# A change to a kernel

A Trainium2 kernel in raw Bass. Each change is traced through the code before it is run; then its result is given, and at the end why.

## The inputs

From the reference program:

~~~python
D_MODEL = 1024
BATCH = 1
SEQ = 1024
DEPTH = 1
DEC_BATCH = 8
DEC_SEQ = 1
PAST_LEN = 1024
PAGE_SIZE = 128
HEAD_DIM = 64
H_A = 8
KV_A = 2
G_A = H_A // KV_A
H_B = 8
WINDOW_A = 128
DILATIONS = ((128, 1), (512, 4), (2048, 16))
WINDOW_B = 2048
BLOCK = 128
BAND = 128
ROT_DIM = HEAD_DIM // 4
ROPE_THETA = 500000.0
Q_A = H_A * HEAD_DIM
K_A = KV_A * HEAD_DIM
Q_B = H_B * HEAD_DIM
D_MIX = Q_A + Q_B
D_IN = Q_A + 2 * K_A + 3 * Q_B
SPLITS = (Q_A, Q_A + K_A, Q_A + 2 * K_A, Q_A + 2 * K_A + Q_B, Q_A + 2 * K_A + 2 * Q_B)
PEER_HEADS = 8
PEER_QDIM = 256
N_KEYS = 128
N_EXPERTS = N_KEYS * N_KEYS
PEER_TOPK = 16
PEER_CHUNK = 128
EPS = 1e-6
kernel_name = 'hymba_swa_sink_dilated_peer_step'
_drawn_inputs = setup_inputs
def setup_inputs(seed: int = 0) -> dict:
    key = jax.random.key(seed)
    ks = jax.random.split(key, 17)
    nrm = lambda k, shape, scale: scale * jax.random.normal(k, shape, jnp.float32)
    w_a_buf = min(WINDOW_A, PAST_LEN)
    w_b_buf = min(WINDOW_B, PAST_LEN)
    return {
        'x_prompt': nrm(ks[0], (BATCH, SEQ, D_MODEL), 1.0),
        'x_sample': nrm(ks[1], (DEC_BATCH, DEC_SEQ, D_MODEL), 1.0),
        'cache_swa_kv': nrm(ks[2], (DEPTH, DEC_BATCH, w_a_buf, 2, KV_A, HEAD_DIM), 1.0),
        'cache_dil_kv': nrm(ks[3], (DEPTH, DEC_BATCH, w_b_buf, 2, H_B, HEAD_DIM), 1.0),
        'attn_norm': 1.0 + nrm(ks[4], (DEPTH, D_MODEL), 0.02),
        'w_in': nrm(ks[5], (DEPTH, D_MODEL, D_IN), D_MODEL ** -0.5),
        'sinks': nrm(ks[6], (DEPTH, H_A), 0.5),
        'out_norm_a': 1.0 + nrm(ks[7], (DEPTH, Q_A), 0.02),
        'out_norm_b': 1.0 + nrm(ks[8], (DEPTH, Q_B), 0.02),
        'w_out': nrm(ks[9], (DEPTH, D_MIX, D_MODEL), D_MIX ** -0.5),
        'ffn_norm': 1.0 + nrm(ks[10], (DEPTH, D_MODEL), 0.02),
        'peer_w_q': nrm(ks[11], (DEPTH, D_MODEL, PEER_HEADS * PEER_QDIM), D_MODEL ** -0.5),
        'peer_sub_keys': nrm(ks[12], (DEPTH, PEER_HEADS, 2, N_KEYS, PEER_QDIM // 2), (PEER_QDIM // 2) ** -0.5),
        'peer_u': nrm(ks[13], (DEPTH, N_EXPERTS, D_MODEL), D_MODEL ** -0.5),
        'peer_v': nrm(ks[14], (DEPTH, N_EXPERTS, D_MODEL), PEER_HEADS ** -0.5),
        'final_norm': 1.0 + nrm(ks[15], (D_MODEL,), 0.02),
    }
def setup_inputs(seed=0):
    import zlib
    import numpy as np
    out = dict(_drawn_inputs(seed))
    spreads = {}
    factors = {'sinks': 6.324,
     'out_norm_a': 10.429,
     'out_norm_b': 10.375,
     'ffn_norm': 10.481,
     'final_norm': 8.112}
    for name, (base, spread) in spreads.items():
        noise = np.random.default_rng([zlib.crc32(name.encode()), seed]).standard_normal(out[name].shape)
        drawn = base * np.exp(spread * noise) if base else spread * noise
        out[name] = jnp.asarray(drawn.astype(out[name].dtype))
    for name, factor in factors.items():
        out[name] = (out[name] * factor).astype(out[name].dtype)
    return out
~~~

## The kernel

This version passes the check below. Parts that the changes do not touch are left out, as marked.

~~~python
from contextlib import ExitStack
import concourse.bass as bass
from concourse import mybir
F32 = mybir.dt.float32
U32 = mybir.dt.uint32
I32 = mybir.dt.int32
ALU = mybir.AluOpType
ACT = mybir.ActivationFunctionType
AX_X = mybir.AxisListType.X
P = 128
D = 1024
NT = 8
NS = 8
KD = D // P
HD = 64
D_IN = 2304
HEADS = 8
# ... lines 18 to 22 left out
MAGIC = float(0x5F3759DF)
QA, KVA, QB, KB, VB_, END = 0, 512, 768, 1280, 1792, 2304
# ... lines 25 to 32 stand in the diff
LAG = 18
WIDE = 264
SC_SLOTS = 4
PLACE_IN_GROUP = {t: s for g in GROUPS for s, t in enumerate(g)}
GROUP_OF = {t: g for g, group in enumerate(GROUPS) for t in group}
IN_OF = {t: g for g, group in enumerate(IN_GROUPS) for t in group}
IN_ORDER = tuple(t for g in IN_GROUPS for t in g)
IN_0 = [("in", 0, c) for c in CHUNKS]
OUT = [[("out", g, half) for half in range(2)] for g in range(len(GROUPS))]
QUERY = [[("q", g, quarter) for quarter in range(4)] for g in range(len(GROUPS))]
W_LOADS = (
# ... lines 44 to 50 stand in the diff
    return NS if t == SAMPLE else P
def bands_of(group):
    prompt = tuple(t for t in group if t != SAMPLE)
    out = [(0, prompt)]
    if SAMPLE in group:
        out.append((len(prompt), (SAMPLE,)))
    return out
def projection_stages(g):
    items = [(c, t) for c in CHUNKS for t in IN_GROUPS[g]]
    out = []
    for i in range(len(items) + 3):
        if i < len(items):
            c, t = items[i]
            if c == "kva":
                out.append(("xg", t, 0, 0, 0.0, 1.3))
            out.append(("z", c, t, 0, 7.0 if c != "kva" else 3.8, 0.0))
        if 1 <= i <= len(items):
            c, t = items[i - 1]
            out.append(("ze", c, t, 0 if i < len(items) else 2, 0.0, 0.0 if c == "vb" else 1.6))
        if 3 <= i and items[i - 3][0] != "vb" and items[i - 3][1] != SAMPLE:
            out.append(("zv", *items[i - 3], 0, 0.0, 0.0))
        if 2 <= i <= len(items) + 1 and items[i - 2][0] != "vb" and items[i - 2][1] != SAMPLE:
            out.append(("zt", *items[i - 2], 0 if i < len(items) else 1, 1.7, 0.0))
    return out
def attention_stages(t):
    blocks = t + 1
    out = []
    if t == 0:
        for a in range(HEADS + 1):
            if a < HEADS:
                out += [("s", t, a, 0, 0.8, 0.0), ("sm", t, a, 0, 0.0, 2.0), ("se", t, a, 0, 0.0, 0.0)]
            if a:
                out += [("p", t, a - 1, 0, 1.4, 0.0), ("pe", t, a - 1, 0, 0.0, 0.0), ("v", t, a - 1, 0, 1.1, 0.0),
                        ("vd", t, a - 1, 0, 0.0, 0.6), ("vo", t, a - 1, 0, 0.0, 0.0)]
    else:
        for a in range(HEADS):
            out += [("s", t, a, 0, 0.5 + 0.22 * blocks, 0.0), ("sm", t, a, 1, 0.0, 1.2 + 0.14 * blocks),
                    ("se", t, a, 0, 0.0, 0.0), ("p", t, a, 1 if t < 4 else 2, 0.8 + 0.4 * blocks, 0.0),
                    ("pe", t, a, 1, 0.0, 0.0), ("v", t, a, 1, 0.6 + 0.28 * blocks, 0.0), ("vd", t, a, 0, 0.0, 0.6),
                    ("vo", t, a, 1, 0.0, 0.0)]
    return out + norm_stages(t)
# ... lines 92 to 94 left out
def sample_stages():
    out = [("sin", 0, 0, 0, 0.0, 2.0)]
    for r in range(NS):
        out += [("smul", r, 0, 2, 0.0, 2.6), ("smul", r, 1, 0, 0.0, 1.6)]
    out += [("ssc", 0, 0, 1, 1.5, 0.0), ("ssm", 0, 0, 1, 0.0, 2.5), ("sse", 0, 0, 1, 0.0, 0.0),
            ("ssd", 0, 0, 1, 0.0, 1.5), ("spr", 0, 0, 1, 1.5, 0.0), ("spe", 0, 0, 1, 0.0, 0.0)]
    out += [("spv", r, 0, 2, 2.2, 0.0) for r in range(NS)]
    out += [("sod", 0, 0, 1, 0.0, 2.0), ("sfo", 0, 0, 1, 1.8, 0.0), ("so", 0, 0, 1, 0.0, 1.2)]
    return out + norm_stages(SAMPLE)
# ... lines 104 to 107 left out
        after = first[i + 1] if i + 1 < len(first) else [None, None]
# ... lines 109 to 111 left out
def ranking_stages(g):
    group = GROUPS[g]
    wide = 3.3 if len(group) == 1 else 3.9
    keys = 0.4 * len(group)
    def scores(h):
        out = []
        for i in (2 * h, 2 * h + 1):
            out += [("q", g, i, 0, wide, 0.0), ("qe", g, i, 1, 0.0, 0.0), ("k", g, i, 1, keys, 0.0),
                    ("ke", g, i, 1, 0.0, 0.0)]
        return out
    def ranks(h):
        out = []
        for s, tiles in bands_of(group):
            for t in tiles:
                out += [("r0", g, h, 0, 0.0, 3.3, t), ("r1", g, h, 0, 0.0, 2.2, t)]
            out += [("r2", g, h, 0, 0.0, 1.9, tiles), ("r3", g, h, 0, 0.0, 2.0, tiles)]
        return out + [("ge", g, h, 0, 0.0, 0.0), ("gd", g, h, 1, 0.0, 0.9)]
    out = scores(0)
    for h in range(HEADS):
        one, other = ranks(h), scores(h + 1) if h + 1 < HEADS else []
        while one or other:
            if len(one) >= len(other):
                out.append(one.pop(0))
            else:
                out.append(other.pop(0))
# ... lines 137 to 153 stand in the diff
        return ("f", p)
    if p < AHEAD + NS:
        return ("s", p - AHEAD)
    if p < NT * P + NS:
# ... lines 158 to 177 left out
def times_of(s):
    kind, a, b = s[:3]
    sample = SAMPLE in (a, b) if kind in ("ze", "z") else a == SAMPLE
    n = a + 1 if kind in ("s", "sm", "se", "p", "pe", "v") else 0
    first = n == 1
    group = GROUPS[a] if kind in ("q", "qe", "k", "ke", "ge", "gd") else ()
    if kind == "z":
        return (("PE", 3.8 if a == "kva" else 7.2),)
    if kind == "ze":
        return (("ACT", 0.7),) + ((("DVE", 1.7),) if a != "vb" else ())
    if kind == "o":
        return (("PE", 7.2),)
    if kind == "r0":
        return (("DVE", 3.4),)
    return {
        "xg": (("DVE", 1.4 if a else 3.0),), "zt": (("PE", 0.5 if a == "kva" else 1.8),),
        "zv": (("ACT", 0.35 if a == "kva" else 0.65),),
        "s": (("PE", 0.8 if first else 0.6 + 0.25 * n),), "sm": (("DVE", 1.9 if first else 1.3 + 0.14 * n),),
        "se": (("ACT", 1.4 if first else 1.3 + 0.12 * n),), "p": (("PE", 0.9 if first else 0.8 + 0.4 * n),),
        "pe": (("ACT", 0.5 if first else 0.9 + 0.12 * n),), "v": (("PE", 0.7 if first else 0.7 + 0.3 * n),),
        "vd": (("DVE", 0.6),), "vo": (("ACT", 0.6),),
        "n1": (("ACT", 1.5),), "n2": (("DVE", 2.9),), "n3": (("ACT", 1.3),), "nt": (("PE", 3.3),), "ng": (("ACT", 2.4),),
        "ox": (("DVE", 1.35),), "os": (("ACT", 1.3),), "on": (("DVE", 2.9),), "oh": (("DVE", 1.4),),
        "ht": (("PE", 3.3),), "hv": (("ACT", 1.3),),
        "q": (("PE", 3.4 if len(group) == 1 else 4.0),), "qe": (("ACT", 0.36),), "k": (("PE", 0.45 * len(group)),),
        "ke": (("ACT", 0.4),), "r1": (("DVE", 2.4),), "r2": (("DVE", 2.0),), "r3": (("DVE", 2.1),),
        "ge": (("ACT", 0.3),), "gd": (("DVE", 0.9),),
        "sin": (("DVE", 2.2),), "smul": (("DVE", 2.7 if b == 0 else 1.6),), "ssc": (("PE", 1.6),),
        "ssm": (("DVE", 2.6),), "sse": (("ACT", 1.2),), "ssd": (("DVE", 1.5),), "spr": (("PE", 1.5),),
        "spe": (("ACT", 1.0),), "spv": (("PE", 2.4),), "sod": (("DVE", 2.0),), "sfo": (("PE", 1.8),),
        "so": (("DVE", 1.3),), "sx": (("DVE", 0.3), ("PE", 0.6)), "sy": (("DVE", 0.4),),
    }[kind]
def merged(queues):
    queues = [list(q) for q in queues]
    def work(q):
        return sum(time for s in q for _, time in times_of(s))
    total = [work(q) for q in queues]
# ... lines 215 to 219 left out
BASE = [s for phase in PHASES for s in merged(phase)]
AT = {s[:3] + tuple(s[6:7]): n for n, s in enumerate(BASE)}
def inputs_of(n):
    s = BASE[n]
    kind, a, b = s[:3]
    def at(*key):
# ... lines 226 to 228 left out
    def items(k, back):
        before = [m for m in range(n) if BASE[m][0] == k]
# ... lines 231 to 278 left out
def weights_of(n):
# ... lines 280 to 291 left out
    kind, g, part = W_LOADS[b][i - 1]
# ... lines 293 to 298 left out
HOP = 0.15
class Planner:
    def __init__(self):
        self.on_pe = {}
        self.order = {e: [] for e in ENGINES}
        self.free = dict.fromkeys(ENGINES, 0.0)
        self.parts = {e: [(n, i, time) for n, s in enumerate(BASE) for i, (on, time) in enumerate(times_of(s)) if on == e]
# ... lines 306 to 311 stand in the diff
        for n, s in enumerate(BASE):
            if s[0] == "r3":
# ... lines 314 to 321 left out
        self.landed, self.sent, self.dma, self.pool = {}, 0, 0.0, 0.0
        self.gathers = [(k, p) for p in range(PLACES) for k, q in (("u", pick_u(p)), ("v", pick_v(p))) if q is not None]
        self.nth = {}
        for k in "uv":
# ... lines 326 to 332 stand in the diff
        marks = [(self.given[0, 0], 0)]
        for t in ORDER[1:]:
            p = [p for p in range(PLACES) if pick_u(p) is not None and tile_of(pick_u(p)) == t][0]
# ... lines 336 to 349 stand in the diff
            ended, before, final = section_of(p), section_of(p - 1) if p else None, final_at(p)
            if e == "DVE":
# ... lines 352 to 365 left out
    def ready_stage(self, e):
        if self.base[e] == len(self.parts[e]):
            return None
        n, i, _ = self.parts[e][self.base[e]]
        if i:
            return self.part_end[n, i - 1] + HOP if (n, i - 1) in self.part_end else None
        ready = 0.0
        for m in self.inputs[n]:
            key = (m, len(times_of(BASE[m])) - 1)
            if key not in self.part_end:
                return None
            ready = max(ready, self.part_end[key] + HOP)
        m = self.weights[n]
        if m is not None:
            if (m, 0) not in self.part_end:
                return None
            ready = max(ready, self.part_end[m, 0] + 9.0)
# ... lines 383 to 386 left out
    def ready_pick(self, e):
        while self.pick[e] < len(self.picks[e]):
            kind, p, _ = self.picks[e][self.pick[e]]
# ... lines 390 to 434 left out
        for kind, q, time in self.picks[e][self.pick[e]:self.pick[e] + 40]:
# ... lines 436 to 441 left out
        for n, i, time in self.parts[e][self.base[e]:self.base[e] + 12]:
# ... lines 443 to 445 left out
    def send(self):
# ... lines 447 to 449 left out
        ready = self.pool
        if k == "u":
# ... lines 452 to 454 left out
            key = (n, len(times_of(BASE[n])) - 1)
            if key not in self.part_end:
                return False
            ready = max(ready, self.part_end[key] + HOP)
        older = self.nth[g]
        if older is not None:
            done = self.ends.get(("dot" if k == "u" else "weigh", older[1]))
            if done is None:
# ... lines 463 to 469 stand in the diff
            at = self.landed[g]
            pe, dve = max(self.free["PE"], at - 6.0) + self.load("PE", p), max(self.free["DVE"], at - 6.0) + self.load("DVE", p)
            self.on_pe[p] = pick_v(p)[0] == "s" or pe + 0.6 <= dve
        return True
    def plan(self):
        while True:
# ... lines 476 to 478 left out
            for e in ENGINES:
                stage, pick = self.ready_stage(e), self.ready_pick(e)
# ... lines 481 to 487 left out
                if pick is not None:
                    at = max(now, pick)
# ... lines 490 to 495 left out
            (at, _, what), e = best
            if what == "stage":
                n, i, time = self.parts[e][self.base[e]]
# ... lines 499 to 506 stand in the diff
                self.ends[kind, p] = at + time + HOP
                self.free[e] = at + time
                self.order[e].append((kind, p))
# ... lines 510 to 513 left out
        for kind, p, _ in self.picks["DVE"][self.pick["DVE"]:]:
# ... lines 515 to 519 left out
        for kind, x in self.order[e]:
# ... lines 521 to 526 left out
    def in_time(self):
        at, latest = [], 0.0
# ... lines 529 to 538 left out
PLAN = _planner.in_time()
PLAN_OF = {e: _planner.engine_order(e) for e in ENGINES}
Z_ITEMS = [s[1:3] for w, s in PLAN if w == "stage" and s[0] == "z"]
ZI = {x: i for i, x in enumerate(Z_ITEMS)}
# ... lines 543 to 557 stand in the diff
_dots = _pe = _dve = 0
for _p in range(PLACES):
# ... lines 560 to 582 left out
def build(nc, x_all, xT_all, cache_swa, cache_dil, w_in, sinks, w_out, w_q, keys, peer_u, peer_v, ident, gain_cols,
          ffn_gain, final_gain, rope_cs, mask_b, mask_a, mask_sb, mask_sa, iota16, eye8, eye_tok, head_mask, h_rows,
          y_p, y_s, swa_p, dil_p, swa_s, dil_s):
    with ExitStack() as ctx:
# ... lines 587 to 592 left out
        def need(eng, s, n):
            if n > 0:
                eng.wait_ge(s, n)
        def scratch(name, shape):
            return nc.dram_tensor(name, shape, F32, kind="Internal").ap()
# ... lines 598 to 608 left out
        T = sb("T", [P, 2, KD * WIDE])
        qT = sb("qT", [P, 2, KD, P])
        S = sb("S", [P, D + 256])
# ... lines 612 to 615 left out
        hb = sb("hb", [P, 2, D])
# ... lines 617 to 623 left out
        xT8 = sb("xT8", [P, KD * NS])
# ... lines 625 to 676 left out
        wchunk = [wbuf[:, b, :].rearrange("p (k n) -> p k n", k=KD) for b in range(2)]
# ... lines 678 to 685 stand in the diff
        def columns(t):
# ... lines 687 to 715 left out
        xT_in = [sem(f"xT_in{t}") for t in range(NT + 1)]
# ... lines 717 to 720 left out
        q_in = [sem(f"q_in{i}") for i in range(2)]
        x2_out = [sem(f"x2_out{t}") for t in range(NT + 1)]
        h_out = [sem(f"h_out{t}") for t in range(NT + 1)]
# ... lines 724 to 737 left out
        z_mm = sem("z_mm")
# ... lines 739 to 741 left out
        zt_ev = sem("zt_ev")
        a_s = sem("a_s")
# ... lines 744 to 747 left out
        a_pv = sem("a_pv")
        a_rd = sem("a_rd")
        a_o = sem("a_o")
        n_sq = sem("n_sq")
        n_rs = sem("n_rs")
        n_s = sem("n_s")
# ... lines 754 to 758 left out
        o_h = sem("o_h")
        h_t = sem("h_t")
        h_T = sem("h_T")
        q_mm = sem("q_mm")
# ... lines 763 to 780 left out
        f_sq = sem("f_sq")
# ... lines 782 to 799 left out
        Z_UPTO = [sum(len(CHUNKS) * len(IN_GROUPS[i]) for i in range(g + 1)) for g in range(len(IN_GROUPS))]
        ZT_UPTO = [sum(4 * sum(t != SAMPLE for t in IN_GROUPS[i]) for i in range(g + 1))
# ... lines 802 to 804 left out
        def _(sp):
            def load_weights(b, i):
                kind, g, part = W_LOADS[b][i]
                if i:
                    was, wg, wpart = W_LOADS[b][i - 1]
                    if was == "in":
                        sp.wait_ge(z_mm, ZI[wpart, IN_GROUPS[wg][-1]] + 1)
                    elif was == "out":
# ... lines 813 to 819 stand in the diff
                    w = COLS[part][1]
                    sp.dma_start(flat[b][:, 0:KD * w], w_in[:, KD * c0:KD * (c0 + w)]).then_inc(wt_in[b], 16)
                else:
                    table = w_out if kind == "out" else w_q
                    sp.dma_start(flat[b], table[:, 4096 * part:4096 * (part + 1)]).then_inc(wt_in[b], 16)
            next_load = {}
# ... lines 826 to 832 stand in the diff
                    elif kind == "out":
                        at = ("o", GROUPS[g][-1], 1)
                    else:
                        at = ("q", g, 4 * part + 3)
                    next_load.setdefault(at, []).append((b, i + 1))
            def load_xT(t):
                sp.dma_start(xT_flat[t], xT_all[:, D * t:D * t + KD * rows_of(t)]).then_inc(xT_in[t], 16)
            def load_x(kind, t):
                i = XL[kind, t]
                if i:
                    was, wt = X_LOADS[i - 1]
                    if was == "sq":
                        sp.wait_ge(x_sq, IN_ORDER.index(wt) + 1)
                    else:
                        sp.wait_ge(o_h, OI[wt] + 1)
                        sp.wait_ge(x2_out[wt], 16)
                R = rows_of(t)
                sp.dma_start(xbuf[0:R, :], x_all[t * P:t * P + R, :]).then_inc(x_in, 16)
# ... lines 851 to 879 left out
            def store_q(c, t):
                i = STAGED[c, t]
                sp.wait_ge(zt_ev, ZT[c, t] + 1)
                half = 0 if c == "qa" else 1
# ... lines 884 to 897 stand in the diff
                           for y in Z_ITEMS[:ZI[x] + 1] if y in ZBUF)
            def wait_zbuf(g):
                last = Z_ITEMS[Z_UPTO[g] - 1]
                for slot in range(2):
                    need(sp, zb_out[slot], 16 * stores_of(slot, last))
            def store_rows(t):
                R = rows_of(t)
                rows = slice(t * P, t * P + R)
                sp.wait_ge(o_x2, OI[t] + 1)
                sp.dma_start(x2_scr[rows, :], xbuf[0:R, :]).then_inc(x2_out[t], 16)
                sp.wait_ge(o_h, OI[t] + 1)
# ... lines 909 to 918 stand in the diff
                sp.wait_ge(x2_out[t], 16)
# ... lines 920 to 928 left out
            def cache_rows(dst, r, k_or_v):
                c = cache_dil[r:r + 1, :, k_or_v * 512:k_or_v * 512 + 512].rearrange("r s n -> (r s) n")
# ... lines 931 to 945 stand in the diff
                sp.dma_start(s_newq[:, 1, :], zS_scr[:, QB:KB]).then_inc(snew_in, 16)
# ... lines 947 to 975 left out
            for dst, src in ((maskB[:, :], mask_b), (maskA[:, :], mask_a), (sink[:, :], sinks.broadcast_to([P, HEADS])),
                             (hgain[:, :], ffn_gain.broadcast_to([P, D])), (iota[:, :], iota16),
                             (e8[:, :, :], eye8), (tok8[:, :], eye_tok), (hrow[:, :], h_rows), (fgain[:, :], final_gain.broadcast_to([P, D]))):
                sp.dma_start(dst, src).then_inc(c2_in, 16)
# ... lines 980 to 985 stand in the diff
            ended = set()
            for what, s in PLAN:
                if what == "stage":
                    for b, i in next_load.get(s[:3], ()):
                        load_weights(b, i)
                    if s[0] == "ze":
                        store_z(s[1], s[2])
# ... lines 993 to 1050 stand in the diff
                        sample_masks()
                    elif s[0] == "smul" and s[2] == 1:
                        if s[1] + 1 < NS:
                            sample_keys(s[1] + 1)
                        else:
# ... lines 1056 to 1065 stand in the diff
                    ended.add(t)
                elif copies and s % 40 == 20:
# ... lines 1068 to 1074 stand in the diff
            sp.wait_ge(cache_out, 16 * (NS + 3))
            sp.wait_ge(row_out, 16 * (NT + 1))
            for i in range(2):
                sp.wait_ge(y_out[i], 16 * len(ORDER[i::2]))
                sp.wait_ge(zb_out[i], 16 * stores_of(i, Z_ITEMS[-1]))
        @block.gpsimd
        def _(pool):
# ... lines 1082 to 1103 left out
            for p in range(PLACES):
                u, v = pick_u(p), pick_v(p)
                if u is not None:
                    if u == ("s", 0):
                        pool.wait_ge(sx_idx, 1)
                        pool.wait_ge(h_out[SAMPLE], 16)
# ... lines 1110 to 1118 left out
        def _(pe):
            seen = {"ze": 0, "zv": 0, "ox": 0, "hv": 0, "ng": 0, "ke": 0, "sm": 0, "pe": 0}
            def z(c, t):
# ... lines 1122 to 1129 left out
                if c == CHUNKS[0]:
                    pe.wait_ge(x_g, IN_ORDER.index(t) + 1)
# ... lines 1132 to 1135 left out
                m.then_inc(z_mm, 1)
# ... lines 1137 to 1149 left out
                m.then_inc(zt_mm, 1)
            def scores(t, a):
# ... lines 1152 to 1161 stand in the diff
                if t == 0:
# ... lines 1163 to 1165 left out
                    pe.matmul(pS[:, base + 256:base + 384], qT[rows, 0, p, :], kTA[rows, 0:P],
                              start=True, stop=True).then_inc(a_s, 1)
# ... lines 1168 to 1174 stand in the diff
                pe.matmul(pM[:, 0:256], qT[rows, q, p, :], kTA[rows, (t - 1) * P:(t + 1) * P],
                          start=True, stop=True).then_inc(a_s, 1)
# ... lines 1177 to 1195 left out
            def values(t, a):
# ... lines 1197 to 1199 left out
                if t == 0:
# ... lines 1201 to 1203 left out
                    pe.matmul(out[:, 64:128], PT[:, 5 * par + 1, :], vA[:, 0, par * HD:(par + 1) * HD],
                              start=True, stop=True).then_inc(a_pv, 1)
# ... lines 1206 to 1211 left out
                m.then_inc(a_pv, 1)
            def norm_transposes(t):
                R = rows_of(t)
                pe.wait_ge(n_s, OI[t] + 1)
# ... lines 1216 to 1219 left out
            def out_projection(t, half):
# ... lines 1221 to 1223 left out
                pe.wait_ge(n_T, OI[t] + 1)
# ... lines 1225 to 1230 left out
            def h_transposes(t):
                R = rows_of(t)
                pe.wait_ge(o_h, OI[t] + 1)
# ... lines 1234 to 1237 left out
                m.then_inc(h_t, 1)
            def queries(g, i):
# ... lines 1240 to 1243 left out
                if i == 0:
                    pe.wait_ge(h_T, sum(len(x) for x in GROUPS[:g + 1]))
# ... lines 1246 to 1250 left out
                m.then_inc(q_mm, 1)
# ... lines 1252 to 1260 left out
            def sample_columns():
# ... lines 1262 to 1264 left out
                pe.transpose(pA[:, 8:16], gates[0:8, SLOT[SAMPLE], :], idn[0:8, 0:8]).then_inc(sx_t, 1)
# ... lines 1266 to 1357 left out
        def _(act):
# ... lines 1359 to 1361 left out
            def square(t):
                i, R = IN_ORDER.index(t), rows_of(t)
                if i == 0:
                    act.wait_ge(x_rs, 1)
                act.wait_ge(x_in, 16 * (XL["sq", t] + 1))
                act.activation(xbuf[0:R, :], xbuf[0:R, :], ACT.Square, accum_out=ss[0:R, t:t + 1]).then_inc(x_sq, 1)
            def z_out(c, t):
                i, R, w = ZI[c, t], rows_of(t), COLS[c][1]
                src = pS[0:R, 512 * (i % 2):512 * (i % 2) + w]
                act.wait_ge(z_mm, i + 1)
                act.wait_ge(x_rs, IN_OF[t] + 2)
# ... lines 1373 to 1377 left out
                dst = zbuf[j % 2]
                older = [x for x in ZBUF if ZBUF[x] <= j - 2]
# ... lines 1380 to 1386 stand in the diff
                         src.rearrange("p (a b d) -> p a b d", a=2, b=4), g).then_inc(z_ev, 1)
                elif c == "kva" and t != SAMPLE:
# ... lines 1389 to 1392 left out
            def z_transposed(c, t):
# ... lines 1394 to 1397 left out
                if c == "kva":
                    copy(kTA[:, cols], src[:, 0:P]).then_inc(zt_ev, 1)
                    return
# ... lines 1401 to 1409 stand in the diff
                    j = STAGED[c, t]
                    need(act, q_out[j % 2], 16 * (j // 2))
                    need(act, a_s, seen["s"])
                    copy(qstage[j % 2], src).then_inc(zt_ev, 1)
# ... lines 1414 to 1437 left out
            def head_out(t, a):
# ... lines 1439 to 1441 left out
                act.wait_ge(a_pv, A + 1)
# ... lines 1443 to 1446 left out
            def norm(t):
# ... lines 1448 to 1455 left out
                m.then_inc(n_sq, 1)
            def norm_scale(t):
                R = rows_of(t)
                act.wait_ge(n_sq, OI[t] + 1)
                act.wait_ge(n_rs, OI[t] + 1)
# ... lines 1461 to 1463 left out
                m.then_inc(n_s, 1)
            def norm_gain(t):
                g, R = GROUP_OF[t], rows_of(t)
                act.wait_ge(n_t, OI[t] + 1)
# ... lines 1468 to 1470 left out
            def out_squares(t):
                R = rows_of(t)
                act.wait_ge(o_x2, OI[t] + 1)
                need(act, n_t, seen["nt"])
                if OI[t]:
                    act.wait_ge(h_t, OI[t])
                    act.wait_ge(h_out[ORDER[OI[t] - 1]], 16)
                act.activation(S[0:R, 0:D], xbuf[0:R, :], ACT.Square, accum_out=ssh[0:R, 0:1]).then_inc(o_sq, 1)
            def h_transposed(t):
                g, R = GROUP_OF[t], rows_of(t)
                act.wait_ge(h_t, OI[t] + 1)
# ... lines 1482 to 1485 left out
            def query_out(g, i):
                n = 16 * g + i
                act.wait_ge(q_mm, n + 1)
# ... lines 1489 to 1530 left out
                act.activation(diag[:, i % 4, :], idn[:, :], ACT.Copy,
                               scale=wv[:, section % 2, v[1] % TOPK:v[1] % TOPK + 1]).then_inc(d_set, 1)
# ... lines 1533 to 1539 stand in the diff
                if what != "stage":
                    {"tanh": tanh, "diag": spread, "fsq": final_squares}[what](s)
                    continue
                kind = s[0]
                if kind == "ze":
                    z_out(s[1], s[2])
                    if s[1:3] == ("vb", 0):
                        square(1)
                elif kind == "zv":
# ... lines 1549 to 1560 stand in the diff
                    norm_scale(s[1])
# ... lines 1562 to 1567 left out
                elif kind == "qe":
# ... lines 1569 to 1576 stand in the diff
                    sample_exp()
# ... lines 1578 to 1582 left out
        def _(dve):
# ... lines 1584 to 1604 left out
            def x_gain(t):
                i, g, R = IN_ORDER.index(t), IN_OF[t], rows_of(t)
                if t == IN_GROUPS[g][0]:
# ... lines 1608 to 1610 left out
                    rsqrt(rs[:, cols], ss[:, cols], D, P, n).then_inc(x_rs, 1)
# ... lines 1612 to 1635 left out
            def maxima(t, a):
# ... lines 1637 to 1640 left out
                dve.wait_ge(a_s, A + 1)
                if a == 0:
# ... lines 1643 to 1645 left out
                    if seen["ht"]:
                        dve.wait_ge(h_out[ORDER[seen["ht"] - 1]], 16)
# ... lines 1648 to 1675 left out
            def norm(t):
                R = rows_of(t)
                dve.wait_ge(n_sq, OI[t] + 1)
# ... lines 1679 to 1997 left out
def kernel(x_prompt, x_sample, cache_swa_kv, cache_dil_kv, attn_norm, w_in, sinks, out_norm_a, out_norm_b,
# ... lines 1999 to 2027 left out
    for name in _INS:
        a = np.ascontiguousarray(arrays[name])
        feeds[f"in_{name}"] = a
        args.append(nc.dram_tensor(f"in_{name}", a.shape, mybir.dt.from_np(a.dtype), kind="ExternalInput").ap())
    for name, shape in _OUTS:
        args.append(nc.dram_tensor(f"out_{name}", shape, F32, kind="ExternalOutput").ap())
# ... lines 2034 to 2039 left out
~~~

## The check

Each version is built for the chip and then run in the instruction-level simulator with its race detector on. The run must end, and the outputs must be finite and agree with the reference within bounds. A version can fail by a data race, a semaphore race, a deadlock, NaN or inf, wrong values, a read of memory that it has not written, or a refusal by the build. The simulator fills memory that was never written with NaN and refuses most reads of bytes that still belong to an earlier tile.

## Change 1, to the kernel above

~~~diff
--- before.py
+++ after.py
@@ -25,8 +25,8 @@
 COLS = {"kva": (KVA, 256), "kb": (KB, 512), "vb": (VB_, 512), "qa": (QA, 512), "qb": (QB, 512)}
 CHUNKS = ("kva", "kb", "vb", "qa", "qb")
 SAMPLE = NT
-IN_GROUPS = ((0,), (1,), (2, 3), (4, 5, 6, 7, SAMPLE))
-GROUPS = ((0,), (1,), (2, 3), (4, 5, SAMPLE), (6, 7))
+IN_GROUPS = ((0,), (1, 2), (3, 4), (5, 6), (7, SAMPLE))
+GROUPS = IN_GROUPS
 ORDER = tuple(t for g in GROUPS for t in g)
 OI = {t: i for i, t in enumerate(ORDER)}
 RU, RV = 4, 4
@@ -44,7 +44,8 @@
     [IN_0[0], IN_0[2], IN_0[4], OUT[0][1], *QUERY[0], OUT[1][1], *QUERY[1], OUT[2][1], *QUERY[2],
      OUT[3][1], *QUERY[3], OUT[4][1], QUERY[4][0], QUERY[4][2]],
     [IN_0[1], IN_0[3], OUT[0][0], *[("in", 1, c) for c in CHUNKS], OUT[1][0],
-     *[("in", 2, c) for c in CHUNKS], OUT[2][0], *[("in", 3, c) for c in CHUNKS], OUT[3][0], OUT[4][0], QUERY[4][1], QUERY[4][3]],
+     *[("in", 2, c) for c in CHUNKS], OUT[2][0], *[("in", 3, c) for c in CHUNKS], OUT[3][0],
+     *[("in", 4, c) for c in CHUNKS], OUT[4][0], QUERY[4][1], QUERY[4][3]],
 )
 W_AT = {x: (b, i) for b in range(2) for i, x in enumerate(W_LOADS[b])}
 def rows_of(t):
@@ -137,17 +138,18 @@
     return out
 PHASES = (
     (projection_stages(0) + attention_stages(0) + output_stages(0),),
-    (ranking_stages(0), projection_stages(1) + attention_stages(1)),
+    (ranking_stages(0), projection_stages(1) + attention_stages(1) + attention_stages(2)),
     (output_stages(1),),
-    (ranking_stages(1), projection_stages(2) + attention_stages(2) + attention_stages(3)),
+    (ranking_stages(1), projection_stages(2) + attention_stages(3) + attention_stages(4)),
     (output_stages(2),),
-    (ranking_stages(2), projection_stages(3) + attention_stages(4) + attention_stages(5) + sample_stages()),
+    (ranking_stages(2), projection_stages(3) + attention_stages(5) + attention_stages(6)),
     (output_stages(3),),
-    (ranking_stages(3) + [("sx", 0, 0, 1, 0.5, 0.4), ("sy", 0, 0, 1, 0.0, 0.4)], attention_stages(6) + attention_stages(7)),
+    (ranking_stages(3), projection_stages(4) + attention_stages(7) + sample_stages()),
     (output_stages(4),),
-    (ranking_stages(4),),
+    (ranking_stages(4) + [("sx", 0, 0, 1, 0.5, 0.4), ("sy", 0, 0, 1, 0.0, 0.4)],),
 )
-AHEAD = 6 * P
+SQUARES = {(0, 5): 3, (0, 9): 4, (1, 1): 5, (1, 5): 6, (2, 1): 7, (2, 5): SAMPLE}
+AHEAD = NT * P
 PLACES = NT * P + NS + LAG + 8
 def pick_u(p):
     if p < AHEAD:
@@ -306,6 +308,7 @@
                       for e in ENGINES}
         self.inputs = [inputs_of(n) for n in range(len(BASE))]
         self.weights = [weights_of(n) for n in range(len(BASE))]
+        self.frees = set(self.weights)
         self.base = dict.fromkeys(ENGINES, 0)
         self.part_end, self.begins = {}, {}
         self.given = {}
@@ -326,7 +329,21 @@
             line = [g for g in self.gathers if g[0] == k]
             self.nth.update({g: line[i - (RU if k == "u" else RV)] if i >= (RU if k == "u" else RV) else None
                              for i, g in enumerate(line)})
+        self.others = []
         self.deadlines()
+    def transfers_of(self, n):
+        s = BASE[n]
+        if s[0] == "ht":
+            return 8.4
+        if s[0] == "ze" and s[1] in ("kb", "vb"):
+            return 1.4
+        if s[0] == "zv" and s[2] > 0 and s[1] in ("qa", "qb"):
+            return 1.4
+        if s[0] == "xg":
+            return 2.8
+        if s[0] in ("smul", "spv"):
+            return 0.9
+        return 0.0
     def deadlines(self):
         self.by = []
         cost = [sum(time for on, time in times_of(s) if on != "ACT") for s in BASE]
@@ -336,14 +353,17 @@
             n = self.given[t, 0]
             if n > marks[-1][0]:
                 marks.append((n, max(p - 10, 1)))
-        marks.append((len(BASE) - 1, max(marks[-1][1] + 1, PLACES - 60)))
-        n0, p0 = -1, 0
-        for n1, p1 in marks:
-            whole, done = sum(cost[n0 + 1:n1 + 1]), 0.0
-            for n in range(n0 + 1, n1 + 1):
+        total = [sum(cost[:n + 1]) for n, _ in marks]
+        i = 0
+        self.by = [0.0] * (marks[0][0] + 1)
+        while i + 1 < len(marks):
+            j = max(range(i + 1, len(marks)), key=lambda j: (total[j] - total[i]) / (marks[j][1] - marks[i][1]))
+            done = 0.0
+            for n in range(marks[i][0] + 1, marks[j][0] + 1):
                 done += cost[n]
-                self.by.append(p0 + (p1 - p0) * done / whole)
-            n0, p0 = n1, p1
+                self.by.append(marks[i][1] + (marks[j][1] - marks[i][1]) * done / (total[j] - total[i]))
+            i = j
+        self.by += [PLACES] * (len(BASE) - len(self.by))
     def pick_line(self, e):
         out = []
         for p in range(PLACES):
@@ -463,7 +483,12 @@
                 return False
             ready = max(ready, done + HOP)
         self.pool = ready + 1.15
-        self.dma = max(self.dma, ready + 1.3) + 1.38
+        if k == "u" and p % 40 == 20 and p < 160:
+            self.others.append((ready, 11.0))
+        for job in sorted(j for j in self.others if j[0] <= ready):
+            self.dma = max(self.dma, job[0]) + job[1]
+            self.others.remove(job)
+        self.dma = max(self.dma, ready + 1.3) + 1.42
         self.landed[g] = self.dma + 1.6
         self.sent += 1
         if k == "v":
@@ -499,8 +524,11 @@
                 self.base[e] += 1
                 self.begins.setdefault(n, at)
                 self.part_end[n, i] = self.free[e] = at + time
-                if not i:
-                    self.order[e].append(("stage", n))
+                if i + 1 == len(times_of(BASE[n])):
+                    us = self.transfers_of(n) + (5.6 if n in self.frees else 0.0)
+                    if us:
+                        self.others.append((at + time + 0.5, us))
+                self.order[e].append(("stage", n))
             else:
                 kind, p, time = self.picks[e][self.pick[e]]
                 self.pick[e] += 1
@@ -543,15 +571,15 @@
 ZBUF = {x: i for i, x in enumerate(x for x in Z_ITEMS if x[0] != "vb" or x[1] == SAMPLE)}
 ROPED = {x: i for i, x in enumerate(x for x in Z_ITEMS if x[0] != "vb")}
 ZT = {x: i for i, x in enumerate(x for x in Z_ITEMS if x[0] != "vb" and x[1] != SAMPLE)}
-STAGED = {x: i for i, x in enumerate(x for x in Z_ITEMS if x[0] in ("qa", "qb") and 1 < x[1] < NT)}
-SLOTS = 6
+STAGED = {x: i for i, x in enumerate(x for x in Z_ITEMS if x[0] in ("qa", "qb") and 0 < x[1] < NT)}
+SLOTS = 5
 SLOT = {t: i % SLOTS for t, i in OI.items()}
 R3 = [s for w, s in PLAN if w == "stage" and s[0] == "r3"]
 RANKED = {(t, s[2]): i + 1 for i, s in enumerate(R3) for t in s[6]}
 def width_of(group):
     return sum(rows_of(t) for t in group)
-X_LOADS = ([("sq", 0), ("sq", 1), ("o", 0), ("sq", 2), ("sq", 3), ("o", 1)]
-           + [("sq", t) for t in IN_GROUPS[3]] + [("o", t) for t in ORDER[2:]])
+X_LOADS = (("sq", 0), ("sq", 1), ("sq", 2), ("o", 0), ("sq", 3), ("sq", 4), ("o", 1), ("o", 2), ("sq", 5), ("sq", 6),
+           ("o", 3), ("o", 4), ("sq", 7), ("sq", SAMPLE), ("o", 5), ("o", 6), ("o", 7), ("o", SAMPLE))
 XL = {x: i for i, x in enumerate(X_LOADS)}
 U_ENTRY, U_FREE = {}, []
 V_ENTRY, V_FREE = {}, []
@@ -678,8 +706,9 @@
         PTf = PT[:, :, :].rearrange("p b n -> p (b n)")
         zbuf = [qT[:, 1, 4 * i:4 * i + 4, :].rearrange("p b n -> p (b n)") for i in range(2)]
         qstage = [qT[:, 0, 4 * i:4 * i + 4, :] for i in range(2)]
-        xT_flat = {0: T[:, 0, 0:D], 1: T[:, 1, 0:D], 2: T[:, 0, 0:D], 3: T[:, 0, D:2 * D], 4: T[:, 1, 0:D],
-                   5: T[:, 1, D:2 * D], 6: S[:, 0:D], 7: PTf[:, 0:D], SAMPLE: xT8[:, :]}
+        xT_flat = {t: T[:, IN_OF[t] % 2, IN_GROUPS[IN_OF[t]].index(t) * D:(IN_GROUPS[IN_OF[t]].index(t) + 1) * D]
+                   for t in range(NT)}
+        xT_flat[SAMPLE] = xT8[:, :]
         xT = {t: x.rearrange("p (k n) -> p k n", k=KD) for t, x in xT_flat.items()}
         hT = [T[:, g % 2, 0:KD * width_of(group)].rearrange("p (k n) -> p k n", k=KD)
               for g, group in enumerate(GROUPS)]
@@ -813,7 +842,7 @@
                         sp.wait_ge(o_mm, 2 * (OI[GROUPS[wg][-1]] + 1))
                     else:
                         sp.wait_ge(q_mm, 16 * wg + 4 * (wpart + 1))
-                    if (kind, g, part) == ("out", 3, 0):
+                    if (kind, g, part) == ("out", 4, 0):
                         sp.wait_ge(s_fold, 1)
                 if kind == "in":
                     c0 = sum(COLS[c][1] for c in CHUNKS[:CHUNKS.index(part)])
@@ -826,7 +855,7 @@
             for b in range(2):
                 for i in range(len(W_LOADS[b]) - 1):
                     kind, g, part = W_LOADS[b][i]
-                    if W_LOADS[b][i + 1] == ("out", 3, 0):
+                    if W_LOADS[b][i + 1] == ("out", 4, 0):
                         at = ("sfo", 0, 0)
                     elif kind == "in":
                         at = ("z", part, IN_GROUPS[g][-1])
@@ -884,14 +913,13 @@
                 sp.dma_start(qT_scr[t, :, 512 * half:512 * half + 512],
                              qstage[i % 2].rearrange("p b n -> p (b n)")).then_inc(q_out[i % 2], 16)
             def load_q(t):
-                n = sum(s[1] <= (3 if t < 4 else NT) for s in STAGED)
+                g = IN_OF[t]
+                n = sum(IN_OF[s[1]] <= g for s in STAGED)
                 sp.wait_ge(q_out[0], 16 * ((n + 1) // 2))
                 sp.wait_ge(q_out[1], 16 * (n // 2))
-                g = 2 if t < 4 else 3
                 sp.wait_ge(zt_mm, ZT_UPTO[g])
                 wait_zbuf(g)
-                if t > 1:
-                    need(sp, a_s, 8 * (t - 1) if t not in (2, 4) else 8 * t)
+                sp.wait_ge(a_s, 8 * IN_GROUPS[g][0])
                 sp.dma_start(qT[:, t % 2, :, :].rearrange("p b n -> p (b n)"), qT_scr[t]).then_inc(q_in[t % 2], 16)
             def stores_of(slot, x):
                 return sum(ZBUF[y] % 2 == slot and (y[1] == SAMPLE or y[0] == "kb" or y == ("kva", NT - 1))
@@ -909,10 +937,8 @@
                 sp.dma_start(h_scr[rows, :], S[0:R, 0:D]).then_inc(h_out[t], 16)
             def load_hb(t):
                 sp.wait_ge(h_out[t], 16)
-                if t == 7:
-                    sp.wait_ge(f_sq, OI[SAMPLE] + 1)
-                elif t >= 2:
-                    sp.wait_ge(f_sq, OI[t - 2] + 1)
+                if t >= 2:
+                    sp.wait_ge(f_sq, t - 1)
                 sp.dma_start(hb[:, t % 2, :], h_scr[t * P:(t + 1) * P, :]).then_inc(hb_in[t % 2], 16)
             def load_acc(t):
                 i, R = OI[t], rows_of(t)
@@ -931,15 +957,15 @@
                 return ((dst[:, 0, :], c[896:1024, :]), (dst[0:96, 1, :], c[512:896:4, :]),
                         (dst[96:128, 1, :], c[0:512:16, :]))
             def sample_in():
-                sp.wait_ge(z_mm, Z_UPTO[3])
-                wait_zbuf(3)
+                sp.wait_ge(z_mm, Z_UPTO[4])
+                wait_zbuf(4)
                 sp.dma_start(dil_s[:, 1023, :], zS_scr[:, KB:END]).then_inc(cache_out, 16)
                 sp.dma_start(swa_s[:, 127 * 256:], zS_scr[:, KVA:QB]).then_inc(cache_out, 16)
-                sp.wait_ge(a_pv, 8 * 6)
-                sp.wait_ge(n_sq, 6)
-                sp.wait_ge(n_s, 6)
-                sp.wait_ge(o_h, 4)
-                sp.wait_ge(x2_out[3], 16)
+                sp.wait_ge(a_pv, 8 * 8)
+                sp.wait_ge(n_sq, 8)
+                sp.wait_ge(n_s, 8)
+                sp.wait_ge(o_h, 7)
+                sp.wait_ge(x2_out[6], 16)
                 sp.dma_start(s_newA, zS_scr[:, KVA:QB]).then_inc(snew_in, 16)
                 sp.dma_start(s_newB.rearrange("p a n -> p (a n)"), zS_scr[:, KB:END]).then_inc(snew_in, 16)
                 sp.dma_start(s_newq[:, 0, :], zS_scr[:, QA:KVA]).then_inc(snew_in, 16)
@@ -980,6 +1006,7 @@
             for r in range(NS):
                 sp.dma_start(s_sink[r * 8:r * 8 + 8, :], sinks.rearrange("a h -> h a")).then_inc(c2_in, 16)
             load_xT(1)
+            load_xT(2)
             load_xT(SAMPLE)
             copies = list(range(NS))
             waiting = []
@@ -993,58 +1020,37 @@
                         if s[1:3] == ("kb", 0):
                             load_x("sq", 1)
                         if s[1:3] == ("qb", 0):
-                            load_x("o", 0)
+                            load_x("sq", 2)
                         if s[1:3] == ("kva", 0):
                             sp.dma_start(keysT[:, :, :], keys).then_inc(keys_in, 16)
                     elif s[0] == "zv":
                         if s[1:3] in STAGED:
                             store_q(s[1], s[2])
-                        if s[1:3] == ("qb", 3):
-                            load_q(2)
-                            load_q(3)
-                        if s[1:3] == ("qb", 7):
-                            load_q(4)
-                            load_q(5)
+                        if s[1] == "qb" and s[2] in (2, 4, 6, 7):
+                            if s[2] < 7:
+                                load_q(s[2] - 1)
+                            load_q(s[2])
                     elif s[0] == "s" and s[1] == 0 and s[2] % 2 == 0:
+                        if s[2] == 4:
+                            load_x("o", 0)
                         cache_copy(copies.pop(0))
                         if s[2] == 6:
                             sp.dma_start(swa_s[:, 0:127 * 256].rearrange("r (a b) -> r a b", a=16),
                                          cache_swa[:, 256:].rearrange("r (a b) -> r a b", a=16)).then_inc(cache_out, 16)
-                    elif s[0] == "vo" and s[2] == HEADS - 1 and s[1] in (4, 5):
-                        load_q(s[1] + 2)
                     elif s[0] == "ht":
                         t = s[1]
                         store_rows(t)
                         waiting += [("hb", t)] if t != SAMPLE else []
                         waiting.append(("acc", t))
-                        if t == 0:
-                            load_x("sq", 2)
-                        if t == 1:
-                            load_x("sq", 4)
-                        if t in (2, 4, 5, 6):
+                        if t in (1, 3, 5, 7):
                             load_x("o", ORDER[OI[t] + 1])
-                        if t == SAMPLE:
-                            load_x("o", 6)
-                        if t == 3:
-                            sp.wait_ge(q_mm, 32)
-                            load_xT(4)
-                            load_xT(5)
-                            sp.wait_ge(h_t, 4)
-                            sp.wait_ge(h_out[3], 16)
-                            load_xT(6)
-                            sp.wait_ge(a_pv, 32)
-                            load_xT(7)
-                    elif s[0] == "s" and s[1:3] == (1, 2):
-                        load_x("sq", 3)
-                    elif s[0] == "s" and s[1:3] == (1, 6):
-                        load_x("o", 1)
-                    elif s[0] == "q" and s[1] == 1 and 1 <= s[2] <= 4:
-                        load_x("sq", IN_GROUPS[3][s[2]])
-                    elif s[0] == "n1" and s[1] == 2:
-                        load_x("o", 2)
+                    elif s[0] == "q" and s[1:3] in SQUARES:
+                        load_x("sq", SQUARES[s[1:3]])
+                    elif s[0] == "n1" and s[1] in (1, 3, 5):
+                        load_x("o", s[1])
                     elif s[0] == "n1" and s[1] == SAMPLE:
                         sp.wait_ge(s_out, 1)
-                        load_x("o", 4)
+                        load_x("o", 7)
                     elif s[0] == "sin":
                         sample_in()
                         sample_keys(0)
@@ -1056,10 +1062,12 @@
                             sample_values(0)
                     elif s[0] == "spv" and s[1] + 1 < NS:
                         sample_values(s[1] + 1)
-                    if s[:3] == ("o", 1, 1):
-                        sp.wait_ge(q_mm, 16)
-                        load_xT(2)
-                        load_xT(3)
+                    if s[0] == "o" and s[1] in (1, 3, 5) and s[2] == 1:
+                        g = GROUP_OF[s[1]]
+                        sp.wait_ge(q_mm, 16 * g)
+                        for t in IN_GROUPS[g + 1]:
+                            if t != SAMPLE:
+                                load_xT(t)
                 elif final_at(s - 3) is not None:
                     t = final_at(s - 3)
                     store_y(t)
@@ -1068,7 +1076,7 @@
                     cache_copy(copies.pop(0))
                 for item in list(waiting):
                     kind, t = item
-                    before = {7: SAMPLE}.get(t, t - 2) if kind == "hb" else (ORDER[OI[t] - 2] if OI[t] >= 2 else -1)
+                    before = t - 2
                     if before < 0 or before in ended:
                         waiting.remove(item)
                         (load_hb if kind == "hb" else load_acc)(t)
@@ -1152,10 +1160,10 @@
                 A, p, par = 8 * t + a, a // 2, a % 2
                 rows = slice(64 * par, 64 * par + 64)
                 if a == 0:
-                    if t < 2:
-                        pe.wait_ge(zt_ev, ZT_UPTO[t])
+                    if t == 0:
+                        pe.wait_ge(zt_ev, ZT_UPTO[0])
                     else:
-                        pe.wait_ge(q_in[t % 2], 16 * (t // 2))
+                        pe.wait_ge(q_in[t % 2], 16 * ((t + 1) // 2))
                     pe.wait_ge(z_ev, seen["ze"])
                     pe.wait_ge(zt_ev, seen["zv"])
                     need(pe, o_x2, seen["ox"])
@@ -1168,7 +1176,7 @@
                     return
                 need(pe, a_max, A)
                 need(pe, a_o, A)
-                q = 0 if t == 1 else t % 2
+                q = t % 2
                 for b0, b1 in halves_of(blocks_of(t)):
                     pe.matmul(pS[:, b0 * P:b1 * P], qT[rows, q, 4 + p, :], KTB[rows, p, b0 * P:b1 * P],
                               start=True, stop=True)
@@ -1380,7 +1388,7 @@
                 need(act, zt_mm, sum(x in ZT for x in older))
                 need(act, zb_out[j % 2], 16 * sum(
                     (x[1] == SAMPLE or x[0] == "kb" or x == ("kva", NT - 1)) and ZBUF[x] % 2 == j % 2 for x in older))
-                if j < 2 or t in IN_GROUPS[3]:
+                if t > 1:
                     need(act, a_s, seen["s"])
                 if c == "qa":
                     copy(dst[0:R, :].rearrange("p (b a d) -> p a b d", a=2, b=4),
@@ -1401,9 +1409,7 @@
                 src = src.rearrange("p (b n) -> p b n", b=4)
                 if c == "kb":
                     copy(KTB[:, :, cols], src).then_inc(zt_ev, 1)
-                elif t < 2:
-                    if t == 1:
-                        act.wait_ge(a_s, 8)
+                elif t == 0:
                     half = 0 if c == "qa" else 4
                     copy(qT[:, 0, half:half + 4, :], src).then_inc(zt_ev, 1)
                 else:
@@ -1533,7 +1539,7 @@
             def final_squares(t):
                 i, R = OI[t], rows_of(t)
                 act.wait_ge(f_acc, i + 1)
-                junk = hb[0:R, 1 if t == SAMPLE else t % 2, :]
+                junk = hb[0:R, t % 2, :]
                 act.activation(junk, accs[0:R, i % 2, :], ACT.Square, accum_out=ssf[0:R, 0:1]).then_inc(f_sq, 1)
             square(0)
             for what, s in PLAN_OF["ACT"]:
@@ -1549,12 +1555,12 @@
                     z_transposed(s[1], s[2])
                 elif kind == "se":
                     softmax(s[1], s[2])
-                    if s[1:3] in ((1, 1), (1, 4)):
-                        square(2 if s[2] == 1 else 3)
                 elif kind == "pe":
                     probs_out(s[1], s[2])
                 elif kind == "vo":
                     head_out(s[1], s[2])
+                    if s[1:3] == (0, 0):
+                        square(2)
                 elif kind == "n1":
                     norm(s[1])
                 elif kind == "n3":
@@ -1569,8 +1575,8 @@
                     query_out(s[1], s[2])
                 elif kind == "ke":
                     scores_out(s[1], s[2])
-                    if s[1] == 1 and s[2] <= 4:
-                        square(IN_GROUPS[3][s[2]])
+                    if s[1:3] in SQUARES:
+                        square(SQUARES[s[1:3]])
                 elif kind == "ge":
                     gate_exp(s[1], s[2])
                 elif kind == "sse":
~~~

### Trace

1. Hunks in order.
- IN_GROUPS becomes (0),(1,2),(3,4),(5,6),(7,SAMPLE), and GROUPS equals it, so ORDER is 0..8.
- W_LOADS gains the in-4 chunks on buffer 1.
- PHASES, SQUARES and AHEAD=1024 change, and the sample moves to the end.
- The planner changes `frees`, `others`, `transfers_of`, `deadlines`, and how `order` is filled.
- STAGED now starts at tile 1; SLOTS goes from 6 to 5; X_LOADS is rewritten.
- xT_flat of tiles 0 to 7 moves wholly into T (SAMPLE stays in xT8), and the s_fold guard moves to ("out",4,0).
- load_q, load_hb and the sample_in constants change.
- SP triggers for load_x, load_q and load_xT change.
- PE `scores` changes its q_in count and q half.
- ACT changes the z_out guard, z_transposed, the junk slot and the places of `square`.

2. T as xT and hT. Group g uses T[:, g%2] for both. At the start tiles 1 and 2 go to T[1] at 0:1024 and 1024:2048, inside 8*264=2112. Does a later load overwrite a live hT? At ("o",1,1), g=1, `sp.wait_ge(q_mm, 16 * g)` waits for 16, so group 0's queries are done and T[0] takes tiles 3,4. At ("o",3,1) the wait is 32, so hT[1] is finished and T[1] takes 5,6. At ("o",5,1) the wait is 48 and T[0] takes 7. hT[4] has 136*8=1088 columns, still in T[0], where hT[2] is dead. Within a group, z matmuls precede the norm transposes and the h transposes in PE program order, and PE matmuls complete in that order. These reuses are ordered.

3. The q path. STAGED for group 1 is qa1, qa2, qb1, qb2 as j=0..3; `need(act, q_out[j % 2], 16 * (j // 2))` counts earlier uses of a half. At zv(qb,2), load_q(1) and load_q(2) have n=4 and wait 32 on each q_out. The DMA page of the Trainium skill says only the full increment shows landed data; these totals require every issued store. They also wait zt_mm ZT_UPTO[1], the zbuf stores, and a_s 8. So qT[:,1] (zbuf) and qT[:,0] (qstage) are idle.

4. Middle and last groups. load_q(3) and (4) wait a_s 24, load_q(5) and (6) wait 40, load_q(7) waits 56 with n=14 and 112 on each q_out. Consumer counts `16 * ((t + 1) // 2)`: tiles 1,3,5,7 wait 16,32,48,64; tiles 2,4,6 wait 16,32,48. These match load counts per half, and `q = t % 2` matches the destination, tile 1 included.

5. Does load_q(7) overwrite the sample's zbuf? Group 4 has ten items; (qb,7) is index 8, so its zv stage is emitted at i=11, while ze(qb,SAMPLE) is emitted at i=10. SP therefore issues the sample's store first, and `wait_zbuf(g)` counts it.

6. Guards removed on ACT. `if t > 1: need(act, a_s, seen["s"])` leaves out tile 1. Its z_out writes qT[:,1]; attention 0 reads `qT[rows, 0, p, :]`, the other half, and load_q(1) comes later. Tile 2 waits 8, tiles 3,4 wait 24. The removed `act.wait_ge(a_s, 8)` of tile 1's transposes is covered by `need(act, a_s, seen["s"])` in the staged branch.

7. xbuf order. X_LOADS against the triggers:
- sq1 at ze(kb,0), sq2 at ze(qb,0), o0 at s(0,4);
- sq3 at q(0,5), sq4 at q(0,9), o1 at n1(1), o2 at ht(1);
- sq5 at q(1,1), sq6 at q(1,5), o3 at n1(3), o4 at ht(3);
- sq7 at q(2,1), sqS at q(2,5), o5 at n1(5), o6 at ht(5);
- o7 at n1(SAMPLE), oS at ht(7).

8. Can n1(1) come before q(0,9) in the merged phase? That would make SP wait x_sq 5 with sq4 not yet issued, a deadlock. By times_of, ranking 0 is about 162 us and q(0,9) falls near 49 percent. The other queue is about 106 for projection, 87 for attention 1 and 97 for attention 2, so n1(1) falls near 63 percent. If the merge is proportional, as `work` and `total` suggest, sq4 is first. The merge loop itself is left out. For n1(3) and n1(5) the paired q(.,5) stands earlier still.

9. Do square and load_x wait in a ring? square(2) runs at vo(0,0), before s(0,4), where o0 waits x_sq 3. square(3) at ke(0,5) waits for the load SP issues at q(0,5), which waits o_h 1 and x2_out[0]; output 0 is a phase earlier. sq4 waits x_sq 4, from ke(0,5). Every wait points backwards in stage order.

10. x_gain needs its group's squares: squares 1,2 end in phase 1; 3,4 lie in ranking 0; 5,6 in ranking 1; 7 and SAMPLE in ranking 2. Each is one phase before its projection.

11. Sample. sample_in waits a_pv 64, n_sq 8, n_s 8 (tiles 0..7), o_h 7 and x2_out[6] (outputs 0..6), all before sin. z_mm Z_UPTO[4] frees weight buffer 1, whose next load ("out",4,0) waits s_fold, issued at sfo. The sample buffers' aliases are left out, so whether one lies in T[1], now hT[3] during ranking 3, cannot be settled here.

12. hb. load_hb(t) waits f_sq t-1, the final squares of tile t-2 under the order 0..8. The sample's junk is hb[:,0]; tile 6 used it, and DVE's final_scale of tile 6 waits for its final squares on f_sq before DVE raises the f_acc that the sample's final squares wait for. `before = t - 2` matches for hb and acc.

13. Planner. Marks increase in both coordinates, so no division by zero is seen; the `by` list is filled to len(BASE). Each engine appends a stage once, for its own part, in increasing n. engine_order's body is left out. The `seen` counts on ACT of PE stages suggest that it fills in all stages.

14. SLOTS=5. Tiles 5,6 take slots 0,1; tile 7 and the sample take 2,3. Old picks of tiles 0..3 end by about place 530, while the tile 5 and tile 7 deadlines lie near 630 and 886. The guarding waits are left out.

15. Weighing. Nothing printed fails. The riskiest new access is load_q(1) and load_q(2) over zbuf and qstage; it is closed by the waits on q_out, `sp.wait_ge(zt_mm, ZT_UPTO[g])`, wait_zbuf and `sp.wait_ge(a_s, 8 * IN_GROUPS[g][0])`. What remains open is unseen: sample aliases, slot waits and the merge. A pass is forecast.

Verdict before the run: it passes the check (chance of passing: 77 in 100).

### Result

The version passed the check.

## Why change 1 passed

A near version deadlocked:

~~~text
DeadlockException: Deadlock detected!
simulate(): machine quiescent with 6 timeline(s) still parked — deadlock:
  Core 0: DVE waits for ACT, ACT waits for PE, PE waits for DVE.
  Core 0: DVE is stuck at I-19712 (Drain, just before kernel.py:1595): x_sq (Sem159) is 2 and must be >= 3. ACT I-15419 (Activation, kernel.py:1377) would add 1, but comes 7 instructions after I-15407, where ACT is stuck; 6 more instructions would add to it.
  Core 0: ACT is stuck at I-15407 (Activation, kernel.py:1371): k_mm (Sem188) is 0 and must be >= 1. PE I-9173 (Matmult, kernel.py:1269) would add 1, but comes 19 instructions after I-9152, where PE is stuck; 79 more instructions would add to it.
[cut]
~~~

From that version to this one (the hunks that bear on the fault; one other is left out):

~~~diff
--- before.py
+++ after.py
@@ -149,5 +149,5 @@
     (ranking_stages(4) + [("sx", 0, 0, 1, 0.5, 0.4), ("sy", 0, 0, 1, 0.0, 0.4)],),
 )
-SQUARES = {(0, 1): 2, (0, 5): 3, (0, 9): 4, (1, 1): 5, (1, 5): 6, (2, 1): 7, (2, 5): SAMPLE}
+SQUARES = {(0, 5): 3, (0, 9): 4, (1, 1): 5, (1, 5): 6, (2, 1): 7, (2, 5): SAMPLE}
 AHEAD = NT * P
 PLACES = NT * P + NS + LAG + 8
@@ -580,5 +579,5 @@
 def width_of(group):
     return sum(rows_of(t) for t in group)
-X_LOADS = (("sq", 0), ("sq", 1), ("o", 0), ("sq", 2), ("sq", 3), ("sq", 4), ("o", 1), ("o", 2), ("sq", 5), ("sq", 6),
+X_LOADS = (("sq", 0), ("sq", 1), ("sq", 2), ("o", 0), ("sq", 3), ("sq", 4), ("o", 1), ("o", 2), ("sq", 5), ("sq", 6),
            ("o", 3), ("o", 4), ("sq", 7), ("sq", SAMPLE), ("o", 5), ("o", 6), ("o", 7), ("o", SAMPLE))
 XL = {x: i for i, x in enumerate(X_LOADS)}
@@ -1022,5 +1021,5 @@
                             load_x("sq", 1)
                         if s[1:3] == ("qb", 0):
-                            load_x("o", 0)
+                            load_x("sq", 2)
                         if s[1:3] == ("kva", 0):
                             sp.dma_start(keysT[:, :, :], keys).then_inc(keys_in, 16)
@@ -1033,4 +1032,6 @@
                             load_q(s[2])
                     elif s[0] == "s" and s[1] == 0 and s[2] % 2 == 0:
+                        if s[2] == 4:
+                            load_x("o", 0)
                         cache_copy(copies.pop(0))
                         if s[2] == 6:
@@ -1042,11 +1043,8 @@
                         waiting += [("hb", t)] if t != SAMPLE else []
                         waiting.append(("acc", t))
-                        if t == 0:
-                            load_x("sq", 2)
                         if t in (1, 3, 5, 7):
                             load_x("o", ORDER[OI[t] + 1])
                     elif s[0] == "q" and s[1:3] in SQUARES:
-                        if s[1:3] != (0, 1):
-                            load_x("sq", SQUARES[s[1:3]])
+                        load_x("sq", SQUARES[s[1:3]])
                     elif s[0] == "n1" and s[1] in (1, 3, 5):
                         load_x("o", s[1])
@@ -1562,4 +1560,6 @@
                 elif kind == "vo":
                     head_out(s[1], s[2])
+                    if s[1:3] == (0, 0):
+                        square(2)
                 elif kind == "n1":
                     norm(s[1])
~~~

The easiest break is the square of tile 2. `IN_GROUPS` now pairs tiles 1 and 2, so the group's gain needs three squares before any of its projection runs. The near version's message shows that need: DVE is parked because `x_sq` "is 2 and must be >= 3".

There `SQUARES` held `(0, 1): 2`, so ACT reached `square(2)` only at "ke" (0, 1), inside `ranking_stages(0)`. That ranking shares a phase with `projection_stages(1)`, whose "xg" DVE had already reached. ACT was parked on `k_mm` (0, needs 1), likely at the first "ke". PE was parked before the matmul that raises it, waiting for DVE, likely on the gain. ACT I-15419, the missing increment, came 7 instructions after the stuck one.

The passing version has `if s[1:3] == (0, 0): square(2)` at "vo", one phase earlier. Its data is ready there because `load_x("sq", 2)` moved to "ze" ("qb", 0), ahead of `load_x("o", 0)`, now issued at "s" (0, 4), and `X_LOADS` follows that order.

The rule is from code and message: a square must precede, in ACT's order, everything that can wait on its group's gain. One hunk between the two versions is not printed, and no run isolates it.

The trace in hindsight. The forecast was right. Steps 9 and 10 reach the deciding place: `square(2)` at "vo" (0, 0), squares 1 and 2 ending in the first phase.

Step 8's "near 49 percent" is off. By `times_of`, 82.6 of 162.6 us precede q(0,9), about 51. The projection sums to 105.0, not 106, and n1(1) falls near 62, so under a proportional merge the order holds.

Step 10's "Each is one phase before its projection" fits only squares 1 and 2. For example, squares 3 and 4 share a phase with `ranking_stages(0)`, while `projection_stages(2)` is two entries of `PHASES` later.

Step 8 leaned on the left-out merge loop, 11 on unseen aliases, 13 on `engine_order`, 14 on unseen slot waits. The pass settles these doubts for this plan in the simulator, not for the chip.

To carry over. When a change regroups tiles whose statistics are reduced together, recount the group's wait and check that each member's producing instruction, and the load feeding it, comes earlier in its engine's order than any stage that can wait on that group.
